# A change to a kernel

A Trainium2 kernel in Tile. Each change is traced through the code before it is run; then its result is given, and at the end why.

## The reference

~~~python
import numpy as np
def setup_inputs():
    return {
        "x": np.random.randn(8192, 8192).astype(np.float32),
        "k": 1,
    }
def reference(x: np.ndarray, k: int) -> np.ndarray:
    return np.rot90(x, k)
import numpy as _np_drawn
_drawn = setup_inputs
def setup_inputs():
    _np_drawn.random.seed(146725708)
    return _drawn()
~~~

## The kernel

This version passes the check below.

~~~python
import copy
import concourse.bass as bass
import concourse.tile as tile
from concourse import mybir
P = 128
R = 1024
T = R // P
W = 4096
G = 4
J = W // (G * P)
CH = G * P
F = G * R
SLOTS = T * J - 1
END = T // 2
H = 2
LAND = 2
OUTS = 3
FEW = 16
LEFT = 4
LINE = 1024
HEAD = 224
def whole_reads(nc):
    for fn in nc.m.functions:
        for block in fn.blocks:
            for n, ins in enumerate(block.instructions):
                if not isinstance(ins, mybir.InstDMACopy):
                    continue
                src = ins.ins[0]
                ap = [list(d) for d in src.ap]
                if len(ap) == 3 and ap[2][0] == 1 and ap[1][0] == ap[2][1]:
                    ap = [ap[0], [1, 1], [1, ap[1][1] * ap[2][1]]]
                    block.instructions[n] = copy.replace(
                        ins,
                        ins=[copy.replace(src, ap=ap)],
                        ant_dge_precooked=False,
                    )
def slot(kk, t, j):
    at = t * J + j if kk % 2 == 0 else J + t + j * T
    return (at + kk // 2 * (J + 1)) % SLOTS
def kernel_body(tc: tile.TileContext, x: bass.AP, k: bass.AP, out: bass.AP):
    nc = tc.nc
    assert k == 1, f"only k=1 supported, got {k}"
    nc.at_finalize(whole_reads)
    N, M = x.shape
    dt = x.dtype
    macros = [(r0, c0) for r0 in range(0, N, R) for c0 in range(0, M, W)]
    KK = len(macros)
    n_out = KK * J
    n_load = KK * T
    assert T == J
    outs = [(kk, range(T), [j]) for kk in range(KK - 1) for j in range(J)]
    wide = T // END
    for t in range(0, T, END):
        for j in range(0, J, wide):
            outs.append((KK - 1, range(t, t + END), range(j, j + wide)))
    assert len(outs) == n_out
    n_few = n_out - J + 2
    kk, ts, js = outs[n_few]
    assert len(js) == 2 and END * P * H * G == F
    blocks = [(j, g * P, P) for j in reversed(js) for g in range(G)]
    few = [[(js[-1], g * P // 2 + h * FEW, P // 2) for g in range(G)] for h in range(H)]
    outs[n_few] = (kk, ts, js, few)
    outs.insert(n_few + 1, (kk, ts, js, [blocks[2 : 2 + G], blocks[2 + G :]]))
    n_out += 1
    def halves(n):
        if len(outs[n]) == 4:
            return outs[n][3]
        blocks = [(j, g * P, P) for j in reversed(outs[n][2]) for g in range(G)]
        return [blocks[: len(blocks) // H], blocks[len(blocks) // H :]]
    order = [(kk, a, b) for kk in range(KK) for a in range(T) for b in range(J)]
    for i, (kk, t, j) in enumerate(order):
        if i >= SLOTS:
            pk, pj, pt = order[i - SLOTS]
            assert slot(kk, t, j) == slot(pk, pt, pj)
    with tc.tile_critical():
        head = nc.alloc_sbuf_tensor("head", [P, HEAD], dt)
        ident, scratch = head[:, :P], head[:, P : P + 1]
        bufs = [nc.alloc_sbuf_tensor(f"buf{i}", [P, F], dt) for i in range(LAND + OUTS)]
        ring = nc.alloc_sbuf_tensor("ring", [P, SLOTS * CH], dt)
        for b in bufs:
            assert nc.lookup_mloc(b).addr % LINE == 0
        ps = [
            nc.alloc_psum_tensor(f"ps{h}", [P, F // H], mybir.dt.float32)
            for h in range(H)
        ]
        s_id = nc.alloc_semaphore("s_id")
        s_land = [nc.alloc_semaphore(f"s_land{i}") for i in range(LAND + OUTS)]
        s_store = [nc.alloc_semaphore(f"s_store{i}") for i in range(LAND + OUTS)]
        s_rev = nc.alloc_semaphore("s_rev")
        s_first = nc.alloc_semaphore("s_first")
        s_half = nc.alloc_semaphore("s_half")
        s_ev = [nc.alloc_semaphore(f"s_ev{h}") for h in range(H)]
        s_few = nc.alloc_semaphore("s_few")
        def load_buf(m):
            if m < T:
                return m % (LAND + OUTS)
            return LAND + 2 if m == T else (m - T - 1) % LAND
        def out_buf(n):
            e = n - (KK * J - J)
            if e < 0:
                return LAND + (n + 1) % OUTS
            ends = [load_buf(n_load - 2)]
            ends += [LAND + (KK * J - J + i + 1) % OUTS for i in range(OUTS)]
            ends += [load_buf(n_load - 1)]
            few = n_few - (KK * J - J)
            if e != few:
                ends.pop(few)
                e -= e > few
            return ends[e % len(ends)]
        def room_for(e, n):
            b = out_buf(n)
            stores = [i for i in range(n) if out_buf(i) == b]
            loads = [i for i in range(n_load) if load_buf(i) == b]
            assert n_few not in stores
            if stores:
                e.wait_ge(s_store[b], 16 * len(stores))
            elif loads:
                e.wait_ge(s_rev, rev[loads[-1], J - 1])
        def evict(n, h):
            parts = halves(n)
            width = parts[h][0][2]
            f = len(parts[h]) * len(outs[n][1]) * P
            return (
                bufs[out_buf(n)][:width, h * F // H : h * F // H + f],
                ps[h][:width, :f],
            )
        pieces, rev = {}, {}
        done = 0
        for m in range(n_load):
            kk, t = divmod(m, T)
            got = []
            if m >= T:
                full = (s_half, H * (m - T + 1))
                first = (s_first, m - T + 2)
            else:
                full = None
                first = (s_first, 1) if t == T - 1 else None
            begin = wide if kk == KK - 1 else 1
            cuts = [0, begin, J - 1, J] if t == T - 1 else [0, J - 1, J]
            if m < T - 1:
                cuts = [0, J]
            for lo, hi in zip(cuts[:-1], cuts[1:]):
                got.append((lo, hi, first if hi == J else full if lo == 0 else None))
                done += 1
                for j in range(lo, hi):
                    rev[m, j] = done
            pieces[m] = got
        def runs(kk, t, lo, hi):
            at = [slot(kk, t, j) for j in range(lo, hi)]
            i = 0
            while i < len(at):
                n = 1
                step = at[i + 1] - at[i] if i + 1 < len(at) else 1
                if step > 0:
                    while i + n < len(at) and at[i + n] - at[i + n - 1] == step:
                        n += 1
                else:
                    step = 1
                yield lo + i, n, at[i], step
                i += n
        def load(e, m):
            r0, c0 = macros[m // T]
            b = load_buf(m)
            e.dma_start(
                out=bufs[b][:], in_=x[r0 + m % T * P : r0 + (m % T + 1) * P, c0 : c0 + W]
            ).then_inc(s_land[b], 16)
        def uses_before(n_or_m, buf):
            return sum(buf(i) == buf(n_or_m) for i in range(n_or_m))
        for m in range(LAND + OUTS):
            load(nc.sync, m)
        with nc.Block() as block:
            @block.gpsimd
            def _(e):
                e.memset(ident, 0.0).then_inc(s_id, 1)
                e.wait_ge(s_id, 1)
                e.affine_select(
                    out=ident,
                    in_=ident,
                    compare_op=mybir.AluOpType.not_equal,
                    fill=1.0,
                    base=0,
                    pattern=[[-1, P]],
                    channel_multiplier=1,
                ).then_inc(s_id, 1)
            @block.sync
            def _(e):
                for m in range(LAND + OUTS, n_load):
                    last = [i for i in range(m) if load_buf(i) == load_buf(m)]
                    e.wait_ge(s_rev, rev[last[-1], J - 1])
                    load(e, m)
                kk, ts, js, _ = outs[n_few]
                b = out_buf(n_few)
                top = M - macros[kk][1] - (js[-1] + 1) * CH
                left = macros[kk][0] + ts[0] * P
                rows = len(ts) * P
                for h in range(H):
                    e.wait_ge(s_ev[h], n_few + 1)
                    for at in (0, 2 * FEW):
                        for d in range(LEFT):
                            first = top + h * FEW + at + d
                            e.dma_start(
                                out=bass.AP(
                                    tensor=out.tensor,
                                    offset=out[first : first + 1, left : left + 1].offset,
                                    ap=[[LEFT * M, FEW // LEFT], [4 * FEW * M, G], [1, rows]],
                                ),
                                in_=bufs[b][
                                    at + d : at + FEW : LEFT, h * F // H : (h + 1) * F // H
                                ].rearrange("m (g f) -> m g f", f=rows),
                            ).then_inc(s_few, 16)
                e.wait_ge(s_few, 16 * 2 * H * LEFT)
                for b in range(LAND + OUTS):
                    n = sum(out_buf(i) == b and i != n_few for i in range(n_out))
                    if n:
                        e.wait_ge(s_store[b], 16 * n)
            @block.vector
            def _(e):
                for m in range(n_load):
                    kk, t = divmod(m, T)
                    b = load_buf(m)
                    a = bufs[b][:].rearrange("p (j c) -> p j c", c=CH)
                    e.wait_ge(s_land[b], 16 * (uses_before(m, load_buf) + 1))
                    for lo, hi, wait in pieces[m]:
                        if wait:
                            e.wait_ge(*wait)
                        for j, n, at, step in runs(kk, t, lo, hi):
                            v = ring[:, at * CH : (at + (n - 1) * step + 1) * CH]
                            i = e.tensor_copy(
                                out=bass.AP(
                                    tensor=v.tensor,
                                    offset=v.offset,
                                    ap=[v.ap[0], [step * CH, n], [1, CH]],
                                ),
                                in_=a[:, j : j + n, ::-1],
                            )
                        i.then_inc(s_rev, 1)
                for n in range(KK * J - J, n_out):
                    room_for(e, n)
                    e.wait_ge(s_half, H * (n + 1))
                    out_v, in_v = evict(n, H - 1)
                    e.tensor_copy(out=out_v, in_=in_v).then_inc(s_ev[H - 1], 1)
            @block.tensor
            def _(e):
                seen = {}
                def wait(sem, n):
                    if seen.get(sem, 0) < n:
                        seen[sem] = n
                        e.wait_ge(sem, n)
                e.wait_ge(s_id, 2)
                for n, (kk, ts, js, *_) in enumerate(outs):
                    parts = halves(n)
                    rows = len(ts) * P
                    def transpose(t, h, b):
                        j, off, width = parts[h][b]
                        if n:
                            wait(s_ev[h], n)
                        wait(s_rev, rev[kk * T + t, j])
                        at = slot(kk, t, j) * CH + off
                        f = b * rows + (t - ts[0]) * P
                        i = e.transpose(
                            ps[h][:width, f : f + P], ring[:, at : at + width], ident
                        )
                        if t == ts[-1] and b == len(parts[h]) - 1:
                            i.then_inc(s_half, 1)
                        elif t == ts[0] and h == H - 1 and b == len(parts[h]) - 1:
                            i.then_inc(s_first, 1)
                    order = [
                        (t, h, b) for h in range(H) for b in range(len(parts[h])) for t in ts
                    ]
                    if js[0] == 0 and kk < KK - 1:
                        order.sort()
                    for t, h, b in order:
                        transpose(t, h, b)
            @block.scalar
            def _(e):
                e.wait_ge(s_id, 2)
                e.copy(scratch, ident[:, :1])
                for n, (kk, ts, js, *_) in enumerate(outs):
                    r0, c0 = macros[kk]
                    parts = halves(n)
                    rows = len(ts) * P
                    b = out_buf(n)
                    room_for(e, n)
                    for h in range(H if kk < KK - 1 else H - 1):
                        e.wait_ge(s_half, H * n + h + 1)
                        out_v, in_v = evict(n, h)
                        e.copy(out_v, in_v).then_inc(s_ev[h], 1)
                    if n == n_few:
                        continue
                    groups = sum(len(part) for part in parts)
                    top = M - c0 - js[0] * CH - groups * P
                    left = r0 + ts[0] * P
                    for h in range(H):
                        e.wait_ge(s_ev[h], n + 1)
                    e.dma_start(
                        out=out[top : top + groups * P, left : left + rows].rearrange(
                            "(g m) f -> m g f", m=P
                        ),
                        in_=bufs[b][:, : groups * rows].rearrange("m (g f) -> m g f", f=rows),
                    ).then_inc(s_store[b], 16)
_INS = ['x', 'k']
_OUTS = [((8192, 8192), 'float32')]
_NUMBERS = {'k': 1}
def kernel(**inputs):
    import numpy as _np
    import concourse.bacc as _bacc
    import concourse.tile as _tile
    from concourse import mybir as _mybir
    from concourse.bass_utils import run_bass_kernel_spmd as _run
    nc = _bacc.Bacc("TRN2", target_bir_lowering=False, num_devices=1)
    arrays, args = {}, []
    for name in _INS:
        if name in _NUMBERS:
            args.append(_NUMBERS[name])
            continue
        a = _np.ascontiguousarray(inputs[name])
        if a.dtype.kind in "iu":
            a = a.astype(_np.int64)
        arrays[f"in_{name}_dram"] = a
        args.append(nc.dram_tensor(f"in_{name}_dram", a.shape, _mybir.dt.from_np(a.dtype), kind="ExternalInput").ap())
    for i, (shape, dtype) in enumerate(_OUTS):
        dt = _mybir.dt.from_np(_np.dtype(dtype))
        args.append(nc.dram_tensor(f"out_{i}_dram", shape, dt, kind="ExternalOutput").ap())
    with _tile.TileContext(nc) as tc:
        kernel_body(tc, *args)
    r = _run(nc, [arrays], core_ids=[0])
    got = tuple(r.results[0][f"out_{i}_dram"] for i in range(len(_OUTS)))
    return got[0]
~~~

## The check

Each version is built for the chip and then run in the instruction-level simulator with its race detector on. The run must end, and the outputs must be finite and agree with the reference within bounds. A version can fail by a data race, a semaphore race, a deadlock, NaN or inf, wrong values, a read of memory that it has not written, or a refusal by the build. The simulator fills memory that was never written with NaN and refuses most reads of bytes that still belong to an earlier tile. Tile gives a tile its slot at its first write; tiles of one tag take their slots in the order in which the code first writes them, while other ready work may be reordered; a deadlock over slots is found when the kernel is built. The race detector takes semaphore waits and drains, with what follows from them, as order. Queue order serves between TensorE's matmuls and transposes, except in the row-tile case below; on another engine it does not order a compute instruction's write after an earlier compute instruction's read, whatever the distance. It also counts as data races, when nothing orders them, two engines on one PSUM bank and 32-partition quadrant, reads included; two matmuls from different row tiles of one tiling mode into one bank and quadrant; and two Pool instructions in which different Q7 cores both read or both write the same 16 partitions, the cores being counted from each operand's start partition. A wait on an engine's compute instruction covers its earlier compute instructions. Most reads of SBUF or PSUM bytes last written under another tensor's name are refused, padding included.

## Change 1, to the kernel above

~~~diff
--- before.py
+++ after.py
@@ -11,12 +11,16 @@
 CH = G * P
 F = G * R
 SLOTS = T * J - 1
+Q = 32
+BY_DVE = 8
+BY_PE = [0, 4]
 END = T // 2
 H = 2
 LAND = 2
 OUTS = 3
 FEW = 16
 LEFT = 4
+FEW_AT = 3
 LINE = 1024
 HEAD = 224
 def whole_reads(nc):
@@ -35,8 +39,7 @@
                         ant_dge_precooked=False,
                     )
 def slot(kk, t, j):
-    at = t * J + j if kk % 2 == 0 else J + t + j * T
-    return (at + kk // 2 * (J + 1)) % SLOTS
+    return t * J + j if kk % 2 == 0 else j * J + t
 def kernel_body(tc: tile.TileContext, x: bass.AP, k: bass.AP, out: bass.AP):
     nc = tc.nc
     assert k == 1, f"only k=1 supported, got {k}"
@@ -54,24 +57,31 @@
         for j in range(0, J, wide):
             outs.append((KK - 1, range(t, t + END), range(j, j + wide)))
     assert len(outs) == n_out
-    n_few = n_out - J + 2
-    kk, ts, js = outs[n_few]
+    outs = [(*o, [(j, g * P, P) for j in reversed(o[2]) for g in range(G)]) for o in outs]
+    n_few = n_out - FEW_AT
+    kk, ts, js, blocks = outs[n_few]
     assert len(js) == 2 and END * P * H * G == F
-    blocks = [(j, g * P, P) for j in reversed(js) for g in range(G)]
-    few = [[(js[-1], g * P // 2 + h * FEW, P // 2) for g in range(G)] for h in range(H)]
+    few = [(js[-1], g * P // 2 + h * FEW, P // 2) for h in range(H) for g in range(G)]
     outs[n_few] = (kk, ts, js, few)
-    outs.insert(n_few + 1, (kk, ts, js, [blocks[2 : 2 + G], blocks[2 + G :]]))
+    outs.insert(n_few + 1, (kk, ts, js, blocks[2:]))
     n_out += 1
-    def halves(n):
-        if len(outs[n]) == 4:
-            return outs[n][3]
-        blocks = [(j, g * P, P) for j in reversed(outs[n][2]) for g in range(G)]
-        return [blocks[: len(blocks) // H], blocks[len(blocks) // H :]]
-    order = [(kk, a, b) for kk in range(KK) for a in range(T) for b in range(J)]
-    for i, (kk, t, j) in enumerate(order):
-        if i >= SLOTS:
-            pk, pj, pt = order[i - SLOTS]
-            assert slot(kk, t, j) == slot(pk, pt, pj)
+    def in_quadrants(kk, j):
+        return kk < KK - 1 and j not in BY_PE
+    moved = [in_quadrants(kk, js[0]) for kk, _, js, _ in outs]
+    parts, seen = {}, 0
+    for n, (kk, ts, js, blocks) in enumerate(outs):
+        if moved[n]:
+            continue
+        end = len(blocks) * len(ts) * P
+        ends = [F // H, F - CH, F] if kk < KK - 1 else [F // H, end]
+        parts[n] = []
+        for i, (lo, hi) in enumerate(zip([0, *ends], ends)):
+            parts[n].append((seen, i % H, lo, hi))
+            seen += 1
+    def moved_until(n):
+        return sum(moved[: n + 1])
+    def turned_until(n):
+        return sum(len(parts[i]) for i in range(n + 1) if i in parts)
     with tc.tile_critical():
         head = nc.alloc_sbuf_tensor("head", [P, HEAD], dt)
         ident, scratch = head[:, :P], head[:, P : P + 1]
@@ -83,13 +93,15 @@
             nc.alloc_psum_tensor(f"ps{h}", [P, F // H], mybir.dt.float32)
             for h in range(H)
         ]
+        corner = ps[1][:, F // H - CH :]
         s_id = nc.alloc_semaphore("s_id")
         s_land = [nc.alloc_semaphore(f"s_land{i}") for i in range(LAND + OUTS)]
         s_store = [nc.alloc_semaphore(f"s_store{i}") for i in range(LAND + OUTS)]
         s_rev = nc.alloc_semaphore("s_rev")
-        s_first = nc.alloc_semaphore("s_first")
         s_half = nc.alloc_semaphore("s_half")
-        s_ev = [nc.alloc_semaphore(f"s_ev{h}") for h in range(H)]
+        s_ev = nc.alloc_semaphore("s_ev")
+        s_dve = nc.alloc_semaphore("s_dve")
+        s_act = nc.alloc_semaphore("s_act")
         s_few = nc.alloc_semaphore("s_few")
         def load_buf(m):
             if m < T:
@@ -102,10 +114,6 @@
             ends = [load_buf(n_load - 2)]
             ends += [LAND + (KK * J - J + i + 1) % OUTS for i in range(OUTS)]
             ends += [load_buf(n_load - 1)]
-            few = n_few - (KK * J - J)
-            if e != few:
-                ends.pop(few)
-                e -= e > few
             return ends[e % len(ends)]
         def room_for(e, n):
             b = out_buf(n)
@@ -116,48 +124,75 @@
                 e.wait_ge(s_store[b], 16 * len(stores))
             elif loads:
                 e.wait_ge(s_rev, rev[loads[-1], J - 1])
-        def evict(n, h):
-            parts = halves(n)
-            width = parts[h][0][2]
-            f = len(parts[h]) * len(outs[n][1]) * P
-            return (
-                bufs[out_buf(n)][:width, h * F // H : h * F // H + f],
-                ps[h][:width, :f],
-            )
+        def neighbours(js):
+            cuts = [i for i in range(1, len(js)) if js[i] != js[i - 1] + 1]
+            return [js[lo:hi] for lo, hi in zip([0, *cuts], [*cuts, len(js)])]
         pieces, rev = {}, {}
         done = 0
         for m in range(n_load):
             kk, t = divmod(m, T)
-            got = []
-            if m >= T:
-                full = (s_half, H * (m - T + 1))
-                first = (s_first, m - T + 2)
+            by_pe = list(range(J)) if kk == KK - 1 else BY_PE
+            rest = [j for j in range(J) if j not in by_pe]
+            if t < T - 1:
+                got = [js for js in (by_pe, rest) if js]
             else:
-                full = None
-                first = (s_first, 1) if t == T - 1 else None
-            begin = wide if kk == KK - 1 else 1
-            cuts = [0, begin, J - 1, J] if t == T - 1 else [0, J - 1, J]
-            if m < T - 1:
-                cuts = [0, J]
-            for lo, hi in zip(cuts[:-1], cuts[1:]):
-                got.append((lo, hi, first if hi == J else full if lo == 0 else None))
+                if kk == KK - 1:
+                    got = [by_pe[:wide], by_pe[wide:-1], by_pe[-1:]]
+                else:
+                    got = [by_pe[:1], *neighbours(rest[:-1]), by_pe[1:], rest[-1:]]
+            assert sorted(j for js in got for j in js) == list(range(J))
+            pieces[m] = got
+            for js in got:
                 done += 1
-                for j in range(lo, hi):
+                for j in js:
                     rev[m, j] = done
-            pieces[m] = got
-        def runs(kk, t, lo, hi):
-            at = [slot(kk, t, j) for j in range(lo, hi)]
-            i = 0
-            while i < len(at):
-                n = 1
-                step = at[i + 1] - at[i] if i + 1 < len(at) else 1
-                if step > 0:
-                    while i + n < len(at) and at[i + n] - at[i + n - 1] == step:
-                        n += 1
-                else:
-                    step = 1
-                yield lo + i, n, at[i], step
-                i += n
+        def spaced(js):
+            step = js[1] - js[0] if len(js) > 1 else 1
+            n = 1
+            while n < len(js) and js[n] - js[n - 1] == step:
+                n += 1
+            if n == len(js):
+                return js[0], [[step, n]]
+            far = js[n] - js[0]
+            assert js == [js[0] + i * far + s * step for i in range(len(js) // n) for s in range(n)]
+            return js[0], [[far, len(js) // n], [step, n]]
+        def at(v, first, dims):
+            return bass.AP(
+                tensor=v.tensor, offset=v[:, first : first + 1].offset, ap=[v.ap[0], *dims]
+            )
+        def landed(b, js):
+            j, dims = spaced(js)
+            return at(
+                bufs[b][:], (j + 1) * CH - 1, [*([s * CH, n] for s, n in dims), [-1, CH]]
+            )
+        def chunk(kk, t, js):
+            if (t, js[0]) == (T - 1, J - 1):
+                if kk < KK - 1:
+                    return at(corner, 0, [[CH, 1], [1, CH]])
+                return at(ring[:], 0, [[CH, 1], [1, CH]])
+            s, dims = spaced([slot(kk, t, j) for j in js])
+            assert max(slot(kk, t, j) for j in js) < SLOTS
+            return at(ring[:], s * CH, [*([d * CH, n] for d, n in dims), [1, CH]])
+        def moves(n, share):
+            kk, ts, (j,), _ = outs[n]
+            rows = len(ts) * P
+            cut = T - 1 if j == J - 1 else T
+            s, ((step, _),) = spaced([slot(kk, t, j) for t in ts[:cut]])
+            for lo, hi, v, first in ((0, cut, ring[:], s * CH), (cut, T, corner, 0)):
+                for a, q in share if lo < hi else []:
+                    yield (
+                        at(
+                            bufs[out_buf(n)][q * Q : q * Q + Q, :],
+                            lo * P + a * Q,
+                            [[P, hi - lo], [rows, G], [1, Q]],
+                        ),
+                        at(
+                            v[a * Q : a * Q + Q, :],
+                            first + q * Q,
+                            [[step * CH, hi - lo], [P, G], [1, Q]],
+                        ),
+                    )
+        pairs = [(a, q) for q in range(P // Q) for a in range(P // Q)]
         def load(e, m):
             r0, c0 = macros[m // T]
             b = load_buf(m)
@@ -194,7 +229,7 @@
                 left = macros[kk][0] + ts[0] * P
                 rows = len(ts) * P
                 for h in range(H):
-                    e.wait_ge(s_ev[h], n_few + 1)
+                    e.wait_ge(s_ev, parts[n_few][h][0] + 1)
                     for at in (0, 2 * FEW):
                         for d in range(LEFT):
                             first = top + h * FEW + at + d
@@ -218,27 +253,25 @@
                 for m in range(n_load):
                     kk, t = divmod(m, T)
                     b = load_buf(m)
-                    a = bufs[b][:].rearrange("p (j c) -> p j c", c=CH)
+                    n = m - T
+                    if n >= 0 and moved[n]:
+                        room_for(e, n)
+                        e.wait_ge(s_rev, rev[n // J * T + T - 1, n % J])
+                        for to, of in moves(n, pairs[:BY_DVE]):
+                            i = e.tensor_copy(out=to, in_=of)
+                        i.then_inc(s_dve, 1)
                     e.wait_ge(s_land[b], 16 * (uses_before(m, load_buf) + 1))
-                    for lo, hi, wait in pieces[m]:
-                        if wait:
-                            e.wait_ge(*wait)
-                        for j, n, at, step in runs(kk, t, lo, hi):
-                            v = ring[:, at * CH : (at + (n - 1) * step + 1) * CH]
-                            i = e.tensor_copy(
-                                out=bass.AP(
-                                    tensor=v.tensor,
-                                    offset=v.offset,
-                                    ap=[v.ap[0], [step * CH, n], [1, CH]],
-                                ),
-                                in_=a[:, j : j + n, ::-1],
-                            )
-                        i.then_inc(s_rev, 1)
-                for n in range(KK * J - J, n_out):
-                    room_for(e, n)
-                    e.wait_ge(s_half, H * (n + 1))
-                    out_v, in_v = evict(n, H - 1)
-                    e.tensor_copy(out=out_v, in_=in_v).then_inc(s_ev[H - 1], 1)
+                    if n >= 0:
+                        if moved[n]:
+                            e.wait_ge(s_dve, moved_until(n))
+                            e.wait_ge(s_act, moved_until(n))
+                        else:
+                            e.wait_ge(s_half, turned_until(n))
+                    for js in pieces[m]:
+                        if (m, js[0]) == (n_load - 1, J - 1):
+                            e.wait_ge(s_half, turned_until(KK * J - J))
+                        turn = e.transpose if in_quadrants(kk, js[0]) else e.tensor_copy
+                        turn(out=chunk(kk, t, js), in_=landed(b, js)).then_inc(s_rev, 1)
             @block.tensor
             def _(e):
                 seen = {}
@@ -247,51 +280,65 @@
                         seen[sem] = n
                         e.wait_ge(sem, n)
                 e.wait_ge(s_id, 2)
-                for n, (kk, ts, js, *_) in enumerate(outs):
-                    parts = halves(n)
+                used = {}
+                for n, (kk, ts, js, blocks) in enumerate(outs):
+                    if moved[n]:
+                        continue
                     rows = len(ts) * P
-                    def transpose(t, h, b):
-                        j, off, width = parts[h][b]
-                        if n:
-                            wait(s_ev[h], n)
-                        wait(s_rev, rev[kk * T + t, j])
-                        at = slot(kk, t, j) * CH + off
-                        f = b * rows + (t - ts[0]) * P
-                        i = e.transpose(
-                            ps[h][:width, f : f + P], ring[:, at : at + width], ident
-                        )
-                        if t == ts[-1] and b == len(parts[h]) - 1:
-                            i.then_inc(s_half, 1)
-                        elif t == ts[0] and h == H - 1 and b == len(parts[h]) - 1:
-                            i.then_inc(s_first, 1)
+                    if n == KK * J - J:
+                        wait(s_act, moved_until(n))
+                        wait(s_dve, moved_until(n))
                     order = [
-                        (t, h, b) for h in range(H) for b in range(len(parts[h])) for t in ts
+                        (part, f) for part in parts[n] for f in range(part[2], part[3], P)
                     ]
                     if js[0] == 0 and kk < KK - 1:
-                        order.sort()
-                    for t, h, b in order:
-                        transpose(t, h, b)
+                        late = parts[n][-1]
+                        order.sort(key=lambda o: (o[0] == late, o[1] % rows, o[1]))
+                    last = dict(order)
+                    for part, f in order:
+                        _, h, lo, _ = part
+                        j, off, width = blocks[f // rows]
+                        t = ts[f % rows // P]
+                        if used.get(h, part) != part:
+                            wait(s_ev, used[h][0] + 1)
+                        wait(s_rev, rev[kk * T + t, j])
+                        i = e.transpose(
+                            ps[h][:width, f - lo : f - lo + P],
+                            chunk(kk, t, [j])[:, 0, off : off + width],
+                            ident,
+                        )
+                        if f == last[part]:
+                            i.then_inc(s_half, 1)
+                            used[h] = part
             @block.scalar
             def _(e):
                 e.wait_ge(s_id, 2)
                 e.copy(scratch, ident[:, :1])
-                for n, (kk, ts, js, *_) in enumerate(outs):
+                for n, (kk, ts, js, blocks) in enumerate(outs):
                     r0, c0 = macros[kk]
-                    parts = halves(n)
                     rows = len(ts) * P
                     b = out_buf(n)
                     room_for(e, n)
-                    for h in range(H if kk < KK - 1 else H - 1):
-                        e.wait_ge(s_half, H * n + h + 1)
-                        out_v, in_v = evict(n, h)
-                        e.copy(out_v, in_v).then_inc(s_ev[h], 1)
-                    if n == n_few:
-                        continue
-                    groups = sum(len(part) for part in parts)
+                    if moved[n]:
+                        e.wait_ge(s_rev, rev[kk * T + T - 1, js[0]])
+                        for to, of in moves(n, pairs[BY_DVE:]):
+                            i = e.copy(to, of)
+                        i.then_inc(s_act, 1)
+                        e.wait_ge(s_act, moved_until(n))
+                        e.wait_ge(s_dve, moved_until(n))
+                    else:
+                        for k, h, lo, hi in parts[n]:
+                            width = blocks[0][2]
+                            e.wait_ge(s_half, k + 1)
+                            e.copy(
+                                bufs[b][:width, lo:hi], ps[h][:width, : hi - lo]
+                            ).then_inc(s_ev, 1)
+                        if n == n_few:
+                            continue
+                        e.wait_ge(s_ev, turned_until(n))
+                    groups = len(blocks)
                     top = M - c0 - js[0] * CH - groups * P
                     left = r0 + ts[0] * P
-                    for h in range(H):
-                        e.wait_ge(s_ev[h], n + 1)
                     e.dma_start(
                         out=out[top : top + groups * P, left : left + rows].rearrange(
                             "(g m) f -> m g f", m=P
~~~

### Trace

1. The hunks, in order.
- Constants: `Q=32`, `BY_DVE=8`, `BY_PE=[0,4]`, `FEW_AT=3`.
- `slot`: `t*8+j` (even kk), `j*8+t` (odd kk), with no modulo.
- `outs` carries blocks; `n_few=125`; `moved` and `parts` are new.
- `corner = ps[1][:, 1536:]`.
- `s_first` goes, `s_ev` becomes one semaphore, `s_dve` and `s_act` are new.
- `out_buf` loses the `pop`.
- `evict` goes; `pieces` is regrouped; `spaced`, `at`, `landed`, `chunk`, `moves`, `pairs` are new.
- Sync: the few-stores wait on `s_ev`.
- Vector: quadrant moves, `transpose` into the ring or `corner`; the tail evictions go.
- Tensor: only outputs that are not moved.
- Scalar: its share of the moves, all evictions, stores.

2. Numbers. T=J=8, CH=512, F=4096, SLOTS=63, KK=16, n_load=128, wide=2. Each `ps[h]` is 2048 fp32, four banks. `corner` is 512 fp32, the last bank of `ps1`. SBUF and PSUM allocations are unchanged.

3. Do the Python asserts hold? For t<7 the pieces are [0,4] and [1,2,3,5,6,7]; `spaced` gives step 1, n=3, far=4, which rebuilds the list. On odd kk the slots give step 8, far 32. For t=7 the pieces are [0], [1,2,3], [5,6], [4], [7]. Slot 63 arises only for (7,7), which `chunk` diverts before its assert. `ends=[1,3,4,2,0]`, so outputs 120..128 use buffers 1,3,4,2,0,1,3,4,2. Output 125 is the last user of buffer 1, so `assert n_few not in stores` holds. The names `at`, `k` and `seen` rebound inside engine blocks are local there.

4. Are the new operands legal? `corner` is written by `e.transpose` on VectorE in fp32, a 4-byte dtype, which VectorE may write to PSUM. The moves have one PSUM input, 32 partitions starting at a quadrant, later steps inside the row. Whether the builder accepts a VectorE transpose with a PSUM output, or with a reversed three-dimensional free pattern, the Trainium skill does not say; the builder's lines are left out. This stays open and carries no verdict.

5. Ring reuse. Load m=(kk,t) writes `slot(kk,t,j)` for all j, which equals `slot(kk-1,j,t)`: the slots read by output n=m-8. At m=8 (kk=1, t=0) these are slots 0,8,…,56, read by output 0 on TensorE; the wait is `s_half >= turned_until(0)=3`. At m=9 they are 1,9,…,57; the waits are `s_dve >= 1` and `s_act >= 1`. At m=127 piece [7] goes to slot 0, read by output 120 only, behind `e.wait_ge(s_half, turned_until(KK * J - J))`. The moves read the ring after `s_rev >= rev[.., n % J]` on both engines. Every overwrite has its wait.

6. TensorE parts. For kk<15 the parts are (h0, 0..2048), (h1, 2048..3584), (h0, 3584..4096). Part 1 fills `ps1[:, :1536]`, three banks, and leaves `corner` alone. Part 2 reuses `ps0[:, :512]` after `wait(s_ev, used[h][0] + 1)`, 1 for output 0. With the sort for j=0, part 0 ends at f=1920 and part 1 at f=2944, both at t=7 and in that order, so `s_half` counts 1, 2, 3 match ScalarE's `k + 1`. From output 120 on, part 1 spans all of `ps1`, including the corner bank; `wait(s_act, …)` and `wait(s_dve, …)` at `n == KK * J - J` cover the moves of output 119. No conflict with TensorE remains.

7. Can the waits cycle? At m=8 VectorE needs `s_half` 3, which needs `s_ev` 1, which needs `room_for(0)`: buffer 3, `rev[3,7]`, long done. Output 1 uses buffer 4 and needs `rev[8,7]`, given before m=9. At m=127 VectorE raises `s_dve` for output 119 before it waits on `s_half` for output 120, and output 120's `room_for` needs only `rev[126,7]`. Each semaphore among `s_ev`, `s_dve`, `s_act`, `s_half` has one incrementing engine. The chain advances.

8. Output buffers. VectorE writes partitions of q=0,1 and ScalarE those of q=2,3, which are disjoint. Both call `room_for`. The store follows `s_act` and `s_dve` at `moved_until(n)`, or `s_ev` at `turned_until(n)`. The removed tail evictions took their `room_for` and `s_half` waits along, and ScalarE's loop over `parts[n]` has both. Loads still wait for `rev[last, J-1]`, the final piece of every load.

9. Values. An element at partition a*32+i, column g*128+q*32+k lands after the 32×32 block transpose at partition a*32+k, column g*128+q*32+i. The move carries it to partition q*32+k, offset g*1024+t*128+a*32+i. That is the full 128×128 transpose, in the layout the store expects. Output 126 has 6 blocks of 512 columns, parts 0..2048 and 2048..3072, with `groups=6`.

10. Writes to `corner`. The first is at m=7, piece [7], before any read. The next, at m=15, follows `s_dve` and `s_act` at `moved_until(7)=6`. Write against read is ordered.

11. Reads of `corner`: do two engines meet on its bank? For j=7, `cut = T - 1`, so `moves` yields `(cut, T, corner, 0)` for every pair in the share, reading `v[a * Q : a * Q + Q, :]`. `pairs = [(a, q) for q in range(P // Q) for a in range(P // Q)]` has q outermost. `pairs[:8]` is q=0,1 with a=0..3, and `pairs[8:]` is q=2,3 with a=0..3. The source quadrant is a, so both engines read all four quadrants of the one bank, at different columns.

Output 7 is the first case. VectorE, at m=15, waits on `s_store[4] >= 32` (outputs 1 and 4) and `s_rev >= rev[7,7]`; its latest `s_act` wait, at m=14, was `moved_until(6)=5`. ScalarE waits on the same `s_store[4]` and `s_rev` values; its latest `s_dve` wait was also 5. The waits for value 6 stand after the copies: `e.wait_ge(s_dve, moved_until(n))` follows ScalarE's loop, and `e.wait_ge(s_act, moved_until(n))` follows VectorE's. Nothing puts one engine's corner reads before the other's. The Trainium skill, "PSUM — Partial Sum Buffer", states that a ScalarE read and a VectorE read on one bank and quadrant collide even at disjoint columns, and the check counts this as a data race. It recurs at outputs 15, 23, …, 119.

12. Weighing. Steps 3 and 5 to 10 close. A refusal of the VectorE transpose form would come first, but no printed line shows one. The missing order in step 11 is there on every schedule and is reached at output 7 of the first macro tile. The forecast is a data race: a PSUM bank conflict between VectorE and ScalarE reads of `corner`.

Verdict before the run: it fails with a data race (chance of passing: 10 in 100).

### Result

The version failed with a data race.

~~~text
PsumBankConflict: PSUM bank conflict (core 0): DVE READ(ps1) and the earlier Activation READ(ps1) both use PSUM bank 7, partitions 0-31, and nothing orders them: the earlier instruction is Activation instruction #67 and engine DVE is only synchronized with Activation instructions through #53.
Prior Instruction I-3565 : ACT TensorCopy out=[dt.float32@buf4_set+394112:[[4096, 32], [1024, 4], [1, 32]]] in=[dt.float32@ps1_set+1632:[[2048, 32], [128, 4], [1, 32]]] 
Current Instruction I-464 : DVE TensorCopy out=[dt.float32@buf4_set+896:[[4096, 32], [1024, 4], [1, 32]]] in=[dt.float32@ps1_set+1536:[[2048, 32], [128, 4], [1, 32]]] 
~~~

## Trying a fix

Step 11 found it: output 7 on `buf4`. The DVE read at `ps1` column 1536 is `(a, q) = (0, 0)`; the earlier Activation read at 1632 is `(0, 3)`, both bank 7, partitions 0-31. Dividing `pairs` by source quadrant `a` separates the engines without another wait.

~~~diff
--- before.py
+++ after.py
@@ -193,5 +193,5 @@
                         ),
                     )
-        pairs = [(a, q) for q in range(P // Q) for a in range(P // Q)]
+        pairs = [(a, q) for a in range(P // Q) for q in range(P // Q)]
         def load(e, m):
             r0, c0 = macros[m // T]
~~~

VectorE now reads source partitions 0-63 and ScalarE 64-127, so no quadrant of `corner` is read by both engines. All 16 pairs remain, eight per engine. Both engines now write every output partition, but in disjoint 32-column strips; no bank rule applies in SBUF. Existing waits still cover overwrites and stores. The remaining risk is a hidden fault, chiefly wrong values from the multidimensional VectorE transpose, whose values the failed run never compared. Chance of passing: 88 in 100.

The patched version passed the check.

The pass confirms that dividing `pairs` by source quadrant removes the conflict and that the values agree with the reference; it was not run on a chip. The patch cures the fault without a new wait and keeps both engines' copies unordered against each other. It gives up only the split by output partition: each engine now writes all four destination quadrants. The one definition of `pairs` serves every moved output, so no other place needs mending.

## Why change 1 failed

Two engines must not use one PSUM bank and quadrant without order between them, reads at disjoint columns included; different quadrants of a bank run clean. The message shows the rule, and the Trainium skill, "PSUM — Partial Sum Buffer", states it. Before the change ScalarE alone evicted both halves for kk<15, and in the last macro tile the engines read separate tensors, `ps0` and `ps1`. A chip would be harmed too when the reads overlap: status 1004, and colliding readers mostly get wrong data (not run).

The trace in hindsight. Step 11 decided it, by the real cause; buffer 4, `s_store[4] >= 32`, `moved_until(6)=5` and `moved_until(7)=6` recount correctly.

One clause of step 6 is false: "From output 120 on, part 1 spans all of `ps1`". Output 126 has 6 blocks, so `end` = 6·4·128 = 3072 and its part 1 covers 1024 of 2048 columns, short of the corner bank. Output 125 covers all the columns, but its blocks are 64 wide, so its part 1 writes partitions 0 to 63 only. The finding is unaffected.

Other sentences are too wide or inexact. Step 3's piece lists hold for kk<15 only: at kk=15 `by_pe` is every j, so the pieces are [0..7] for t<7 and [0,1], [2..6], [7] for t=7. Step 4's "The moves have one PSUM input" holds only for the reads of `corner`; the other moves read `ring`, in SBUF. Step 5's "writes `slot(kk,t,j)` for all j" leaves out (t, j) = (7, 7), which `chunk` sends to `corner` for kk<15 and to ring slot 0 at kk=15. Step 8 puts `room_for` in ScalarE's loop over `parts[n]`, but `room_for(e, n)` stands before that loop, once per output. Its "or `s_ev` at `turned_until(n)`" does not hold for output 125, whose stores the sync engine issues behind `s_ev` at `parts[n_few][h][0] + 1`, one part at a time. None of these changes the forecast.

Step 4 rested on left-out builder lines. The result settles that doubt for the build and the simulator: the patched version keeps the VectorE transpose into `corner`. On a chip it is not run. The recurrence at outputs 15 to 119 was not shown by a run of its own, since the failing run stopped at its first conflict. The trace named no second fault, and the patched version showed none.

To carry over. When VectorE and ScalarE split copies out of one PSUM bank with no wait between them, list the source quadrants in each engine's share and check that they are disjoint. Disjoint columns or disjoint destinations do not prevent the collision.
